# A change to a kernel

A Trainium2 kernel in raw Bass. Each change is traced through the code before it is run; then its result is given, and at the end why.

## The inputs

From the reference program:

~~~python
D_MODEL = 2048
BATCH = 1
SEQ = 256
DEPTH = 1
CHUNK = 64
H_A = 8
DK_A = 128
DV_A = 128
D_A = H_A * DK_A
H_B = 8
DH_B = 128
D_B = H_B * DH_B
N_PAST_CHUNKS = 8
BAND = N_PAST_CHUNKS + 1
REL_FUTURE = CHUNK - 1
REL_PAST = 2 * CHUNK - 1
N_REL = REL_FUTURE + REL_PAST + 1
D_FF = -(-8 * D_MODEL // (3 * 256)) * 256
N_IN = 4 * D_A + 3 * D_B + 2 * D_MODEL
EPS = 1e-6
N_MIXERS = 3
EXPAND = 2
D_INNER = EXPAND * D_MODEL
CHUNK_2 = 128
A_GROUPS = 8
A_GROUP_DIM = D_INNER // A_GROUPS
B_GROUPS = 8
B_GROUP_DIM = D_INNER // B_GROUPS
POOL_WINDOWS = (2, 4, 8, 16)
C_GROUPS = len(POOL_WINDOWS)
C_GROUP_DIM = D_INNER // C_GROUPS
_drawn_inputs = setup_inputs
def setup_inputs(seed=0):
    out = dict(first_inputs(seed))
    for name, value in second_inputs(seed + 1).items():
        if name != "x":
            out[name + "_2"] = value
    return out
def setup_inputs(seed=0):
    import zlib
    import numpy as np
    out = dict(_drawn_inputs(seed))
    spreads = {}
    factors = {'b_gate': 8.0,
     'norm_mix': 5.113,
     'norm_ffn': 15.246,
     'hgrn_lb_logits': 2.679,
     'hgrn_out_gain': 7.382,
     'q_gain': 8.0,
     'k_gain': 8.0,
     'rel_bias': 22.373,
     'a_v_gain_2': 59.624,
     'a_norm_2': 8.0,
     'a_b_s_2': 8.0}
    for name, (base, spread) in spreads.items():
        noise = np.random.default_rng([zlib.crc32(name.encode()), seed]).standard_normal(out[name].shape)
        drawn = base * np.exp(spread * noise) if base else spread * noise
        out[name] = __import__('jax').numpy.asarray(drawn.astype(out[name].dtype))
    for name, factor in factors.items():
        out[name] = (out[name] * factor).astype(out[name].dtype)
    return out
~~~

## The kernel

This version passes the check below. Parts that the changes do not touch are left out, as marked.

~~~python
from contextlib import ExitStack
import concourse.bass as bass
from concourse import mybir
ALU = mybir.AluOpType
ACT = mybir.ActivationFunctionType
F32 = mybir.dt.float32
F32R = mybir.dt.float32r
AX_X = mybir.AxisListType.X
P = 128
T = 256
TB = T // P
D = 2048
DT = D // P
H = 8
DH = 128
DM = H * DH
CHUNK = 64
N_REL = 191
REL_FUTURE = CHUNK - 1
FF = 5632
FT = FF // P
E2 = 4096
ET = E2 // P
G = 8
EPS = 1e-6
NEG = -3.0e38
LN_MIN = 2.0 ** -64
NB = 512
UK = 2
RING = 4
LEVELS = 8
MASKED = 7
EXT = 384
class Segment:
    def __init__(self, weights, form, steps, rows, first, stride, operand):
        self.w, self.form, self.steps, self.units = weights, form, steps, rows // (UK * P)
        self.first, self.stride = first, stride
        self.operand = operand
        self.pair = 2 * self.units
        assert self.pair % RING == 0
class Chain:
    def __init__(self, eng, sem):
        self.eng, self.sem, self.base, self.step, self.at = eng, sem, 0, 0, 0
    def value(self):
        return self.at + self.base if not self.step else self.step[0] * self.step[1] + (self.base + self.at)
    def link(self, instruction):
        instruction.then_inc(self.sem, 1)
        self.at += 1
        self.eng.wait_ge(self.sem, self.value())
    def enter(self, i, per):
        self.base, self.at, self.step = self.base + self.at, 0, (i, per)
    def leave(self, steps):
        assert self.at == self.step[1], (self.at, self.step[1])
        self.base, self.at, self.step = self.base + steps * self.step[1], 0, 0
def build(nc, x, w_in, b_gate, norm_mix, norm_ffn, lb_logits, out_gain, q_gain, k_gain, rel_bias,
# ... lines 56 to 58 left out
    with ctx:
        top = [(nc.sbuf_base + 63) // 64 * 64]
        def at(name, shape, offset, dt=F32):
            return nc.alloc_sbuf_tensor_at(name, [P] + shape, dt, offset=offset)
        def size(shape):
            n = 4
            for s in shape:
                n *= s
            return n
        def new(name, shape, dt=F32):
            offset = top[0]
            top[0] += (size(shape) + 31) // 32 * 32
            return at(name, shape, offset, dt)
# ... lines 72 to 82 left out
        KB = 1024
        qf = at("qf", [2 * H, T], shared)
        q_a = qf[:, 0:H]
        f_a = qf[:, H:2 * H]
        g_a = at("g_a", [3, H, T], shared + 16 * KB)
        q_b, k_b = g_a[:, 1], g_a[:, 2]
# ... lines 89 to 110 left out
        wide = new("wide", [LEVELS, T])
        wide4 = wide[:].rearrange("p a t -> p (a t)")
# ... lines 113 to 116 left out
        part = at("part", [T], scan_at)
        ident = new("ident", [P])
        flip = new("flip", [P])
        ones = new("ones", [P])
# ... lines 121 to 127 left out
        total = new("total", [T])
# ... lines 129 to 138 left out
        eps_c, gq_c = small[:, 0:1], small[:, 1:2]
# ... lines 140 to 147 left out
        gp = ctx.enter_context(nc.psum_tensor("gp", [P, 2, 2, NB], F32))
        mx = ctx.enter_context(nc.psum_tensor("mx", [P, 4, NB], F32))
        ext = nc.dram_tensor("ext", [H, EXT], F32, kind="Internal").ap()
        hankel = nc.dram_tensor("hankel", [H, P, T], F32, kind="Internal").ap()
        def sem(name):
            return ctx.enter_context(nc.semaphore(name))
# ... lines 154 to 173 left out
        xn_ready = sem("xn_ready")
        turned = sem("turned")
        turned_out = sem("turned_out")
        vec_t = sem("vec_t")
        vec_ready = sem("vec_ready")
        lb_exp = sem("lb_exp")
        lb_max = sem("lb_max")
        sums = sem("sums")
        sums2 = sem("sums2")
        rstd_ready = sem("rstd_ready")
        evac_a = sem("evac_a")
        evac_v = sem("evac_v")
        sig_ready = sem("sig_ready")
        pre_ready = sem("pre_ready")
        ln_ready = sem("ln_ready")
        z_ready = sem("z_ready")
        e_ready = sem("e_ready")
        qk_ready = sem("qk_ready")
        prod_done = sem("prod_done")
        p_ready = sem("p_ready")
        cross_copied = sem("cross_copied")
        v_ready = sem("v_ready")
        head_ready = sem("head_ready")
        pv_done = sem("pv_done")
        o_copied = sem("o_copied")
        sq_ready = sem("sq_ready")
        ms_done = sem("ms_done")
        factors_used = sem("factors_used")
        qk_normed = sem("qk_normed")
        norm_part = sem("norm_part")
        hank_in = sem("hank_in")
        s_done = sem("s_done")
        max_done = sem("max_done")
        exp_done = sem("exp_done")
        pn_ready = sem("pn_ready")
        pt_done = sem("pt_done")
        pt_copied = sem("pt_copied")
        ws_in = sem("ws_in")
        bs_in = sem("bs_in")
        ws_turned = sem("ws_turned")
        ws_ready = sem("ws_ready")
        sv_done = sem("sv_done")
        sv_used = sem("sv_used")
        v_one_in = sem("v_one_in")
        y_f32 = sem("y_f32")
        fin_turned = sem("fin_turned")
        fin_copied = sem("fin_copied")
        gain_in = sem("gain_in")
        out_ready = sem("out_ready")
        out_done = sem("out_done")
        a_op, ff_op, y_op = (a_hi, a_lo), (ff_hi, ff_lo), (y_hi, y_lo)
        ya_op, m_op = (ya_hi, ya_lo), (m_hi, m_lo)
        S = [
            Segment(w_in, "T", 2, D, (0, NB), 2 * NB, a_op),
            Segment(w_in, "N", 2, D, (2 * DM, 2 * DM + NB), 4 * DM, a_op),
            Segment(w_in, "T", 3, D, (3 * DM, 3 * DM + NB), 2 * NB, a_op),
            Segment(w_in, "T", 4, D, (7 * DM, 7 * DM + NB), 2 * NB, a_op),
            Segment(w_proj_a, "T", 2, DM, (0, NB), 2 * NB, ya_op),
            Segment(w_proj_b, "T", 2, DM, (0, NB), 2 * NB, a_op),
            Segment(w_out, "T", 2, D, (0, NB), 2 * NB, m_op),
            Segment(w_ffn_in, "T", FF // NB, D, (0, FF), NB, a_op),
            Segment(w_ffn_out, "T", 2, FF, (0, NB), 2 * NB, ff_op),
            Segment(a_w_in, "N", 4, D, (E2, E2 + NB), 2 * NB, a_op),
            Segment(a_w_in, "T", G, D, (0, 2 * E2), NB, a_op),
            Segment(a_w_out, "N", 2, E2, (0, NB), 2 * NB, y_op),
        ]
        QF, IV, GQK, GATES, PROJ_A, PROJ_B, OUT, FFN_IN, FFN_OUT, V_IN, UG_IN, Y_OUT = range(len(S))
# ... lines 241 to 244 left out
        OPS = {QF: DT, PROJ_A: H, PROJ_B: H, OUT: DT, FFN_IN: DT, FFN_OUT: FT, V_IN: DT, Y_OUT: ET}
# ... lines 246 to 249 left out
        def after(k, i, units):
            return i * S[k].pair + (unit0[k] + units)
        block = ctx.enter_context(nc.Block())
        @block.sync
        def _(sp):
            for b in range(TB):
                sp.dma_start(x_tok[:, b], x[b * P:(b + 1) * P, :]).then_inc(x_in[b], 16)
            def load(k, i):
                s = S[k]
                for j in range(s.pair):
                    if (k, i) != (0, 0) or j >= RING:
                        sp.wait_ge(lo_ready, after(k, i, j + 1 - RING))
                    u = j % s.units
                    c = s.first[j // s.units]
                    src = s.w[u * UK * P:(u + 1) * UK * P, bass.ds(i * s.stride + c, NB)]
                    sp.dma_start(raw[:, j % RING], src.rearrange("(k p) n -> p k n", p=P)).then_inc(
                        raw_in[j % RING], 16)
            load(0, 0)
# ... lines 268 to 279 left out
        def _(pool):
# ... lines 281 to 303 left out
            def weigh(h, buf):
                pool.wait_ge(e_ready, h + 1)
                pool.tensor_copy(key_head[buf][:], keys[:, bass.ds(h, 1)].rearrange("p a t -> p (a t)")).then_inc(head_ready, 1)
                for l in range(LEVELS):
                    w = 1 << l
                    two = decay[buf][:, l].rearrange("p (b h j) -> p b h j", h=2, j=w)
                    qh = q_a[:, bass.ds(h, 1)].rearrange("p a (b h j) -> p (a b) h j", h=2, j=w)
                    kh = keys[:, bass.ds(h, 1)].rearrange("p a (b h j) -> p (a b) h j", h=2, j=w)
                    pool.tensor_tensor(two[:, :, 1, :], two[:, :, 1, :], qh[:, :, 1, :], ALU.mult)
                    last = pool.tensor_tensor(two[:, :, 0, :], two[:, :, 0, :], kh[:, :, 0, :], ALU.mult)
                last.then_inc(qk_ready, 1)
            def head_values(h, which):
                pool.wait_ge(pv_done, h + (H * which + 1))
                pool.tensor_copy(v_head[:], val[:, which, :, bass.ds(h * DH, DH)]).then_inc(v_ready, 1)
            pool.wait_ge(pre_ready, 2)
            weigh(0, 0)
# ... lines 320 to 327 left out
            head_values(H - 1, 0)
            pool.wait_ge(qk_normed, 1)
            pool.wait_ge(hankel_out, 16)
            with pool.Fori(0, H) as h:
# ... lines 332 to 343 left out
        def _(act):
            own = Chain(act, act_self)
            def split(slot, use, used):
                act.wait_ge(raw_in[slot], use)
                if used is not None:
                    act.wait_ge(unit_used, used)
                act.activation(w_hi[:, slot], raw[:, slot], ACT.Copy).then_inc(hi_ready, 1)
            def step(k, i, evac, last=False, mid=None):
                s = S[k]
                for j in range(s.pair):
                    if not (last and j >= s.pair - RING):
                        n = unit0[k] + RING + j
                        split(j % RING, i * (16 * s.pair // RING) + 16 * (n // RING + 1),
                              after(k, i, j + 1))
                    if j % s.units == s.units - 1:
                        b = j // s.units
                        act.wait_ge(unit_used, after(k, i, j + 1))
                        evac(i, b)
                    if mid is not None:
                        mid(i, j)
            def run(k, evac, per=0, final=False, mid=None, begin=0, end=None):
                steps = (S[k].steps if end is None else end) - final
                if steps - begin == 1 and not final:
                    step(k, begin, evac, mid=mid)
                    return
                with act.Fori(begin, steps) as i:
                    own.enter(i - begin if begin else i, per)
                    step(k, i, evac, mid=mid)
                    own.leave(steps - begin)
                if final:
                    step(k, steps, evac, last=True)
            def none(i, b):
                pass
# ... lines 377 to 379 left out
            for which, r, src, n in rows:
                act.dma_start(vec_rows[r:r + n, which], src.rearrange("(r n) -> r n", n=P)).then_inc(vec_in, 16)
            act.dma_start(p_t[0:H, REL_FUTURE + 1:REL_FUTURE + 1 + N_REL], rel_bias).then_inc(rel_in, 16)
            act.wait_ge(ones_set, 1)
# ... lines 384 to 388 left out
            for c in range(2):
                for b in range(TB):
                    if c:
                        act.wait_ge(turned, 4)
                    act.activation(wide4[:, b * D // 2:(b + 1) * D // 2], x_tok[:, b, c * D // 2:(c + 1) * D // 2],
                                   ACT.Copy, scale=rx[:, b:b + 1]).then_inc(xn_ready, 1)
                for g in range(4 * c, 4 * c + 4):
                    for m in (2 * g, 2 * g + 1):
# ... lines 397 to 399 left out
                        act.activation(a_hi[:, m], mx[:, g % 4, (m % 2) * T:(m % 2 + 1) * T], ACT.Copy,
                                       scale=col(GAIN_MIX + m)).then_inc(op_hi, 1)
            for n in range(RING):
                split(n, 16, None)
# ... lines 404 to 408 left out
            act.activation(lbw[:, 2:4], lbw[:, 2:4], ACT.Exp).then_inc(lb_exp, 1)
            def copy_out(dst):
                def evac(i, b):
                    act.activation(dst(i, b), gp[:, b], ACT.Copy).then_inc(bank_free[b], 1)
                return evac
            act.sem_inc(o_copied, 1)
            act.sem_inc(exp_done, 1)
            run(QF, copy_out(lambda i, b: qf[:, bass.ds(i * 8 + 4 * b, 4)].rearrange("p (a c) t -> p a (c t)", a=2)))
            def copied(k):
                for b in range(2):
                    act.wait_ge(bank_free[b], 1 + block0[k + 1] // 2)
            def decay_exp(h, buf):
                act.wait_ge(z_ready, h + 1)
                act.activation(decay[buf][:], decay[buf][:], ACT.Exp).then_inc(e_ready, 1)
            def hgrn_first(i, j):
                if j == 0:
                    copied(QF)
                    act.activation(wide[:], q_a, ACT.Sigmoid).then_inc(sig_ready, 1)
                if j == 1:
                    act.activation(f_a, f_a, ACT.Sigmoid).then_inc(sig_ready, 1)
                if j == 4:
                    act.wait_ge(pre_ready, 1)
                    act.activation(f_a, f_a, ACT.Ln).then_inc(ln_ready, 1)
                if j == 11:
                    decay_exp(0, 0)
            val_out = copy_out(lambda i, b: val[:, bass.ds(i, 1), :, b * NB:(b + 1) * NB].rearrange("p a b n -> p (a b) n"))
            run(IV, val_out, mid=hgrn_first, end=1)
            run(IV, val_out, begin=1)
            def cross_copy(h):
                act.wait_ge(prod_done, h * 3 + 4)
                act.wait_ge(pv_done, h + 1)
                act.activation(p_t[:, P:2 * P], mx[:, 3, 0:P], ACT.Copy).then_inc(cross_copied, 1)
            def hgrn(i, j):
                h, u, b = i * 2 + j // 8, j % 8, j // 8
                if u == 2 and not (isinstance(i, int) and b == 1):
                    decay_exp(h + 1, 1 - b)
                if u == 4:
                    cross_copy(h)
                if u == 6:
                    act.wait_ge(pv_done, h + 2)
                    act.activation(q_a[:, bass.ds(h, 1)].rearrange("p a t -> p (a t)"), mx[:, 3, T:2 * T], ACT.Copy).then_inc(o_copied, 1)
            run(GQK, copy_out(lambda i, b: g_a[:, bass.ds(i, 1), 4 * b:4 * b + 4].rearrange("p a (b c) t -> p (a b) (c t)", c=2)), mid=hgrn)
            def rms(dst, src, dim):
                act.activation(dst, src, ACT.Sqrt, scale=1.0 / dim, bias=eps_c).then_inc(rstd_ready, 1)
            def gate_out(i, b):
                for m in range(4):
                    ins = act.activation(gates[:, bass.ds(i * 8 + (4 * b + m), 1)].rearrange("p a t -> p (a t)"),
                                         gp[:, b, m // 2, (m % 2) * T:(m % 2 + 1) * T], ACT.Sigmoid,
                                         bias=vec[:, 0, bass.ds(i * 8 + (B_GATE + 4 * b + m), 1)])
                ins.then_inc(bank_free[b], 1)
            def hgrn_end(i, j):
                hgrn(i + 3, j)
            def norms(i, j):
                for r, src in enumerate((q_a, q_b, k_b)):
                    if j == 5 * r:
                        copied(GQK)
                        act.wait_ge(o_copied, H + 1)
                        if r:
                            act.wait_ge(factors_used, r)
                        act.activation(wide[:], src, ACT.Square).then_inc(sq_ready, 1)
                    if j == 5 * r + 2:
                        act.wait_ge(ms_done, r + 1)
                        rms(wide4, mx[:].rearrange("p a n -> p (a n)"), DH)
                if j == 3:
                    act.activation(keys[:], g_a[:, 0], ACT.Sigmoid).then_inc(sig_ready, 1)
                if j == 8:
                    act.wait_ge(y_f32, 1)
                    act.activation(ya_hi[:], q_a, ACT.Copy).then_inc(op_hi, H)
            def attention(i, j):
                h, u = (i - 2) * 4 + j // 4, j % 4
                if u == 0:
                    act.wait_ge(max_done, h + 1)
                    act.activation(p_n[:, 0:P], mx[:, 0, 0:P], ACT.Exp, bias=mneg[:, 0:1], accum_out=psum_[:, 0:1])
                    act.activation(p_n[:, P:3 * P], mx[:, 0, P:3 * P], ACT.Exp, bias=mneg[:, 1:2],
                                   accum_out=psum_[:, 1:2]).then_inc(exp_done, 1)
                if u == 2:
                    act.wait_ge(pt_done, h + 1)
                    act.activation(p_t[:], mx[:, 1, 0:3 * P], ACT.Copy).then_inc(pt_copied, 1)
                if u == 3:
                    act.wait_ge(pv_done, h + (H + 2))
                    act.activation(g_a[:, 1, bass.ds(h, 1)].rearrange("p a t -> p (a t)"), mx[:, 3, T:2 * T], ACT.Copy).then_inc(o_copied, 1)
            run(GATES, gate_out, mid=hgrn_end, end=1)
            run(GATES, gate_out, mid=norms, begin=1, end=2)
            run(GATES, gate_out, mid=attention, begin=2)
            act.wait_ge(unit_used, unit0[PROJ_A])
            act.wait_ge(o_copied, 2 * H + 1)
            for c in range(2):
                act.activation(a_hi[:, 4 * c:4 * c + 4], q_b[:, 4 * c:4 * c + 4], ACT.Copy).then_inc(op_hi, 4)
            run(PROJ_A, none)
            def merged(i, b):
                act.wait_ge(evac_v, i * 2 + (b + 1))
                act.activation(m_hi[:, bass.ds(i * 8 + 4 * b, 4)], gates[:, bass.ds(i * 8 + 4 * b, 4)], ACT.Copy).then_inc(op_hi, 4)
            run(PROJ_B, merged)
            def residual(r, gain):
                def evac(i, b):
                    act.wait_ge(evac_v, i * 2 + (5 + 4 * r + b))
                    for m in range(4):
                        ins = act.activation(a_hi[:, bass.ds(i * 8 + (4 * b + m), 1)], x_t[:, bass.ds(i * 8 + (4 * b + m), 1)],
                                             ACT.Copy, scale=vec[:, 0, bass.ds(i * 8 + (gain + 4 * b + m), 1)])
                    ins.then_inc(op_hi, 4)
                    act.activation(wide[:, 0:4], x_t[:, bass.ds(i * 8 + 4 * b, 4)], ACT.Square).then_inc(sq_ready, 1)
                return evac
            def norm_root(i, j):
                if j == 2:
                    act.wait_ge(ms_done, 4)
                    rms(rstd[:, 0], mx[:, 2, 0:T], D)
            run(OUT, residual(0, GAIN_FFN))
            def ffn(i, b):
                if b == 0:
                    act.wait_ge(bank_free[0], i + (block0[FFN_IN] // 2 + 2))
                    act.activation(wide[:, 0:4], wide[:, 0:4], ACT.Silu).then_inc(gated, 1)
                else:
                    act.wait_ge(y_f32, i + 2)
                    act.activation(ff_hi[:, bass.ds(i * 4, 4)], wide[:, 4:8], ACT.Copy).then_inc(op_hi, 4)
            run(FFN_IN, ffn, mid=norm_root, end=1)
            run(FFN_IN, ffn, begin=1)
            run(FFN_OUT, residual(1, GAIN_A))
            def v_first(i, j):
                if j == 2:
                    act.wait_ge(ms_done, 6)
                    rms(rstd[:, 0], mx[:, 2, 0:T], D)
                    rms(r_tok, mx[:, 3, 0:TB], D)
                if j == 6:
                    act.wait_ge(scale_ready, 1)
            def v_out(i, b):
                for t in range(TB):
                    dst = v_g[:, bass.ds(i * 2 + b, 1), t].rearrange("p a n -> p (a n)")
                    own.link(act.activation(dst, gp[:, b, t], ACT.Gelu_apprx_tanh, scale=r_tok[:, t:t + 1]))
                for t in range(TB):
                    dst = v_g[:, bass.ds(i * 2 + b, 1), t].rearrange("p a n -> p (a n)")
                    ins = act.activation(wide4[:, t * NB:(t + 1) * NB], dst, ACT.Square,
                                         accum_out=ssv[:, t, bass.ds(i * 2 + b, 1)])
                own.link(ins)
                act.sem_inc(bank_free[b], 1)
# ... lines 543 to 547 left out
            def ug(i, b):
                if b == 0:
                    act.wait_ge(bank_free[0], i + (block0[UG_IN] // 2 + 2))
                    act.activation(u_act[:], u_act[:], ACT.Gelu_apprx_tanh).then_inc(gated, 1)
                else:
                    act.wait_ge(bank_free[1], i + (block0[UG_IN] // 2 + 2))
                    act.activation(g_act[:], g_act[:], ACT.Silu).then_inc(gated, 1)
                    act.wait_ge(y_f32, i + (2 + S[FFN_IN].steps))
                    act.activation(y_hi[:, bass.ds(i * 4, 4)], y_one[:], ACT.Copy).then_inc(op_hi, 4)
            run(UG_IN, ug)
            def x_turned(i, j):
                g = j - 1
                if 0 <= g < 8:
                    act.wait_ge(fin_turned, g + 1)
                    b, c = g // 4, g % 4
                    act.activation(x_fin[:, b, c * NB:(c + 1) * NB], mx[:, g % 4], ACT.Copy).then_inc(fin_copied, 1)
            def fin(i, b):
                for t in range(TB):
                    if t == 0:
                        act.wait_ge(evac_v, i * 2 + (13 + b))
                    own.link(act.activation(wide4[:, 0:NB], x_fin[:, t, bass.ds(i * 2 * NB + b * NB, NB)], ACT.Square,
                                            accum_out=ssf[:, t, bass.ds(i * 2 + b, 1)]))
            run(Y_OUT, fin, per=4, final=True, mid=x_turned)
            act.sem_inc(sums, 1)
            act.wait_ge(sums2, 2)
            rms(rf, tot, D)
        @block.vector
        def _(dve):
            own = Chain(dve, dve_self)
            def split(slot, n):
                dve.wait_ge(hi_ready, n)
                dve.tensor_tensor(w_lo[:, slot], raw[:, slot], w_hi[:, slot], ALU.subtract).then_inc(lo_ready, 1)
            def step(k, i, evac, last=False, mid=None):
                s = S[k]
                for j in range(s.pair):
                    if not (last and j >= s.pair - RING):
                        split(j % RING, after(k, i, RING + j + 1))
                    if j % s.units == s.units - 1:
                        b = j // s.units
                        dve.wait_ge(unit_used, after(k, i, j + 1))
                        evac(i, b)
                    if mid is not None:
                        mid(i, j)
            def run(k, evac, per=0, final=False, mid=None, begin=0, end=None):
                steps = (S[k].steps if end is None else end) - final
                if steps - begin == 1 and not final:
                    step(k, begin, evac, mid=mid)
                    return
                with dve.Fori(begin, steps) as i:
                    own.enter(i - begin if begin else i, per)
                    step(k, i, evac, mid=mid)
                    own.leave(steps - begin)
                if final:
                    step(k, steps, evac, last=True)
            def none(i, b):
                pass
            dve.memset(small[:, 0:1], EPS)
            dve.memset(gp[:, 0, 0, 0:1], 0.0).then_inc(bank_free[0], 1)
            dve.memset(gp[:, 1, 0, 0:1], 0.0).then_inc(bank_free[1], 1)
            dve.memset(ones[:], 1.0).then_inc(ones_set, 1)
            dve.wait_ge(rel_in, 16)
            dve.tensor_copy(ext_sb[:, 0:REL_FUTURE + 1], ext_sb[:, REL_FUTURE + 1:REL_FUTURE + 2].broadcast_to([H, REL_FUTURE + 1]))
            e = REL_FUTURE + 1 + N_REL
            dve.tensor_copy(ext_sb[:, e:EXT], ext_sb[:, e - 1:e].broadcast_to([H, EXT - e])).then_inc(ext_made, 1)
            dve.wait_ge(vec_t, 1)
            own.link(dve.tensor_copy(vec[:, 0, 0:ROWS0], mx[:, 0, 0:ROWS0]))
            own.link(dve.tensor_copy(vec[:, 1, 0:ROWS1], mx[:, 1, 0:ROWS1]))
            dve.tensor_scalar(gq_c, vec[:, 1, Q_GAIN:Q_GAIN + 1], DH ** -0.5, None, ALU.mult).then_inc(vec_ready, 1)
            for g in range(8):
                for m in (2 * g, 2 * g + 1):
                    dve.wait_ge(op_hi, 2 * g + 2)
                    dve.scalar_tensor_tensor(out=a_lo[:, m], in0=mx[:, g % 4, (m % 2) * T:(m % 2 + 1) * T],
                                             scalar=col(GAIN_MIX + m), in1=a_hi[:, m].bitcast(F32), op0=ALU.mult,
                                             op1=ALU.subtract).then_inc(op_ready, 1)
            for n in range(RING):
                split(n, n + 1)
            l0, l1 = vec[:, 1, LB0:LB0 + H], vec[:, 1, LB1:LB1 + H]
            own.link(dve.tensor_tensor(lbw[:, 0], l0, l1, ALU.max))
            dve.tensor_tensor(lbw[:, 2], l0, lbw[:, 0], ALU.subtract)
            dve.tensor_tensor(lbw[:, 3], l1, lbw[:, 0], ALU.subtract).then_inc(lb_max, 1)
            dve.wait_ge(lb_exp, 1)
            own.link(dve.tensor_tensor(lbw[:, 0], lbw[:, 2], lbw[:, 3], ALU.add))
            own.link(dve.reciprocal(lbw[:, 1], lbw[:, 0]))
            own.link(dve.tensor_tensor(lbw[:, 4], lbw[:, 2], lbw[:, 1], ALU.mult))
            own.link(dve.tensor_scalar(lbw[:, 5], lbw[:, 4], -1.0, 1.0, ALU.mult, ALU.add))
            dve.sem_inc(p_ready, 1)
            dve.sem_inc(sv_used, 1)
            run(QF, none)
            def decays(h, buf, part_):
# ... lines 637 to 639 left out
                for l in range(4 * part_, 4 * part_ + 4 - part_):
                    w = 1 << l
                    b4 = scan[:].rearrange("p (b h j) -> p b h j", h=2, j=w)
                    z4 = out_[:, l].rearrange("p (b h j) -> p b h j", h=2, j=w)
                    ref = b4[:, :, 0, w - 1:w].broadcast_to([P, T // (2 * w), w])
                    if w < CHUNK:
                        dve.tensor_tensor(z4[:, :, 1, :], b4[:, :, 1, :], ref, ALU.subtract)
                    else:
                        dve.tensor_copy(z4[:, :, 1, :], b4[:, :, 1, :])
                    dve.tensor_tensor(z4[:, :, 0, :], ref, b4[:, :, 0, :], ALU.subtract)
                if part_ == 1:
                    z, c1, c2, c3 = out_[:, LEVELS - 1], CHUNK, 2 * CHUNK, 3 * CHUNK
                    dve.tensor_scalar(z[:, c1:c2], scan[:, c1:c2], scan[:, c2 - 1:c2], -1.0, ALU.subtract, ALU.mult)
                    dve.tensor_copy(z[:, c2:c3], scan[:, c2:c3])
                    dve.tensor_scalar(z[:, c3:T], scan[:, c3:T], scan[:, c3 - 1:c3], None, ALU.add)
                    own.link(dve.tensor_scalar(z[:, 0:c1], scan[:, 0:c1], scan[:, c1 - 1:c1], -1.0, ALU.subtract, ALU.mult))
                    dve.tensor_scalar(z[:, 0:c1], z[:, 0:c1], scan[:, c2 - 1:c2], None, ALU.add).then_inc(z_ready, 1)
            def sums_within(h):
                lf = f_a[:, bass.ds(h, 1)].rearrange("p a t -> p (a t)")
                for c in range(T // CHUNK):
                    c0, c1 = c * CHUNK, (c + 1) * CHUNK
                    ins = dve.tensor_tensor_scan(scan[:, c0:c1], ones[:, 0:CHUNK], lf[:, c0:c1], 0.0, ALU.mult, ALU.add)
                own.link(ins)
            def scores(h, b):
                dve.wait_ge(prod_done, h * 3 + (b + 2))
                dve.wait_ge(pv_done, h + 1)
                part8 = mx[:, 0:2].rearrange("p a n -> p (a n)")
                own.link(dve.tensor_tensor(masked[:].rearrange("p l t -> p (l t)"), part8[:, 0:MASKED * P],
                                           masks[:].rearrange("p l t -> p (l t)"), ALU.mult))
                dst = p_t[:, 2 * b * P:(2 * b + 1) * P]
                own.link(dve.tensor_reduce(dst, masked[:].rearrange("p l t -> p t l"), AX_X, ALU.add))
                dve.tensor_tensor(dst[0:CHUNK, CHUNK:P], dst[0:CHUNK, CHUNK:P],
                                  part8[0:CHUNK, MASKED * P:MASKED * P + CHUNK], ALU.add).then_inc(p_ready, 1)
            def hgrn_first(i, j):
                if j == 1:
                    dve.wait_ge(sig_ready, 2)
                    for h in range(H):
                        ins = dve.tensor_scalar(f_a[:, h], f_a[:, h], lbw[:, 5, h:h + 1], lbw[:, 4, h:h + 1], ALU.mult, ALU.add)
                    own.link(ins)
                if j == 2:
                    own.link(dve.tensor_scalar(keys[:], f_a, -1.0, 1.0, ALU.mult, ALU.add))
                if j == 3:
                    dve.tensor_scalar(f_a, f_a, LN_MIN, None, ALU.max).then_inc(pre_ready, 1)
                if j == 5:
                    dve.tensor_tensor(q_a, q_a, wide[:], ALU.mult).then_inc(pre_ready, 1)
                    dve.wait_ge(consts, 2 + MASKED)
                    dve.wait_ge(ln_ready, 1)
                    dve.wait_ge(pre_ready, 2)
                if j in (7, 8):
                    decays(0, 0, j - 7)
            run(IV, none, mid=hgrn_first, end=1)
            run(IV, none, begin=1)
            def hgrn(i, j):
                h, u, b = i * 2 + j // 8, j % 8, j // 8
                if u in (0, 1) and not (isinstance(i, int) and b == 1):
                    if u == 0:
                        dve.wait_ge(prod_done, h * 3 + 1)
                    decays(h + 1, 1 - b, u)
                if u in (2, 4):
                    scores(h, u // 2 - 1)
            run(GQK, none, per=12, mid=hgrn)
            def hgrn_end(i, j):
                hgrn(i + 3, j)
            def norms(i, j):
                flat = lambda a: a.rearrange("p h t -> p (h t)")
                for r, src in enumerate((q_a, q_b, k_b)):
                    two = j - (5 * r + 2)
                    if 0 <= two < 4:
                        dve.wait_ge(rstd_ready, r + 1)
                        heads = slice(2 * two, 2 * two + 2)
                        own.link(dve.reciprocal(wide[:, heads], wide[:, heads]))
                        if r == 0:
                            for h in (2 * two, 2 * two + 1):
                                ins = dve.scalar_tensor_tensor(out=src[:, h], in0=src[:, h], scalar=vec[:, 1, OUT_GAIN + h:OUT_GAIN + h + 1],
                                                               in1=wide[:, h], op0=ALU.mult, op1=ALU.mult)
                        else:
                            gain = gq_c if r == 1 else vec[:, 1, K_GAIN:K_GAIN + 1]
                            ins = dve.scalar_tensor_tensor(out=flat(src[:, heads]), in0=flat(src[:, heads]), scalar=gain,
                                                           in1=flat(wide[:, heads]), op0=ALU.mult, op1=ALU.mult)
                        if two == 3:
                            ins.then_inc(factors_used if r < 2 else qk_normed, 1)
                if j == 6:
                    dve.wait_ge(sig_ready, 3)
                    own.link(dve.tensor_tensor(keys[:], keys[:], g_a[:, 0], ALU.mult))
                if j == 7:
                    dve.wait_ge(factors_used, 1)
                    dve.tensor_tensor(q_a, q_a, keys[:], ALU.mult).then_inc(y_f32, 1)
                if j == 9:
                    dve.wait_ge(op_hi, op0[PROJ_A] + H)
                    dve.tensor_tensor(ya_lo[:], q_a, ya_hi[:].bitcast(F32), ALU.subtract).then_inc(op_ready, H)
            def attention(i, j):
                h, u = (i - 2) * 4 + j // 4, j % 4
                if u == 0:
                    dve.wait_ge(s_done, h + 2)
                    s3 = mx[:, 0, 0:3 * P]
                    hidden = mx[0:CHUNK, 0, 0:3 * P].rearrange("p (a n) -> p a n", n=P)[:, 0:3:2, CHUNK:P]
                    own.link(dve.memset(hidden, NEG))
                    dve.tensor_reduce(mpos[:, 0:1], s3[:, 0:P], AX_X, ALU.max)
                    own.link(dve.tensor_reduce(mpos[:, 1:2], s3[:, P:3 * P], AX_X, ALU.max))
                    dve.tensor_scalar(mneg, mpos, -1.0, None, ALU.mult).then_inc(max_done, 1)
                if u == 1:
                    dve.wait_ge(exp_done, h + 2)
                    own.link(dve.reciprocal(rsum, psum_))
                    dve.tensor_scalar(p_n[:, 0:P], p_n[:, 0:P], rsum[:, 0:1], None, ALU.mult)
                    dve.tensor_scalar(p_n[:, P:3 * P], p_n[:, P:3 * P], rsum[:, 1:2], None, ALU.mult).then_inc(pn_ready, 1)
            run(GATES, none, mid=hgrn_end, end=1)
            run(GATES, none, mid=norms, begin=1, end=2)
            run(GATES, none, per=12, mid=attention, begin=2)
            for c in range(2):
                dve.wait_ge(op_hi, op0[PROJ_B] + 4 * c + 4)
                dve.tensor_tensor(a_lo[:, 4 * c:4 * c + 4], q_b[:, 4 * c:4 * c + 4], a_hi[:, 4 * c:4 * c + 4].bitcast(F32),
                                  ALU.subtract).then_inc(op_ready, 4)
            def proj_a(i, b):
                g4 = gates[:, bass.ds(i * 8 + 4 * b, 4)].rearrange("p (a c) t -> p a (c t)", a=2)
                dve.tensor_tensor(g4, gp[:, b], g4, ALU.mult).then_inc(bank_free[b], 1)
            def proj_b(i, b):
                ga = gates[:, bass.ds(i * 8 + 4 * b, 4)].rearrange("p (a c) t -> p a (c t)", a=2)
                gb = gates[:, bass.ds(i * 8 + (DT + 4 * b), 4)].rearrange("p (a c) t -> p a (c t)", a=2)
                own.link(dve.tensor_tensor(gb, gp[:, b], gb, ALU.mult))
                dve.sem_inc(bank_free[b], 1)
                own.link(dve.tensor_tensor(ga, ga, gb, ALU.add))
                dve.sem_inc(evac_v, 1)
                dve.wait_ge(op_hi, i * 8 + (op0[OUT] + 4 * b + 4))
                four = bass.ds(i * 8 + 4 * b, 4)
                dve.tensor_tensor(m_lo[:, four], gates[:, four], m_hi[:, four].bitcast(F32), ALU.subtract).then_inc(op_ready, 4)
            run(PROJ_A, proj_a)
            run(PROJ_B, proj_b, per=4)
            def residual(r, gain, k):
                def evac(i, b):
                    x4 = x_t[:, bass.ds(i * 8 + 4 * b, 4)].rearrange("p (a c) t -> p a (c t)", a=2)
# ... lines 770 to 778 left out
                    ins.then_inc(op_ready, 4)
                    dve.wait_ge(sq_ready, i * 2 + (4 + 4 * r + b))
                    own.link(dve.tensor_reduce(part[:], wide[:, 0:4].rearrange("p m t -> p t m"), AX_X, ALU.add))
                    own.link(dve.tensor_tensor(total[:], total[:], part[:], ALU.add))
                return evac
            def scaled(dst, b):
                dve.tensor_tensor(dst, gp[:, b].rearrange("p a (c t) -> p (a c) t", c=2), rstd[:].broadcast_to([P, 4, T]),
                                  ALU.mult).then_inc(bank_free[b], 1)
            own.link(dve.memset(total[:], 0.0))
            run(OUT, residual(0, GAIN_FFN, FFN_IN), per=6)
            dve.sem_inc(norm_part, 1)
            def norm_inverse(i, j):
                if j == 2:
                    dve.wait_ge(rstd_ready, 4)
                    own.link(dve.reciprocal(rstd[:], rstd[:]))
            def ffn(i, b):
                if b == 0:
                    scaled(wide[:, 0:4], 0)
                    return
                scaled(wide[:, 4:8], 1)
                dve.wait_ge(bank_free[1], i + (block0[FFN_IN] // 2 + 2))
                dve.wait_ge(gated, i + 1)
                own.link(dve.tensor_tensor(wide[:, 4:8], wide[:, 4:8], wide[:, 0:4], ALU.mult))
                dve.sem_inc(y_f32, 1)
                dve.wait_ge(op_hi, i * 4 + (op0[FFN_OUT] + 4))
                dve.tensor_tensor(ff_lo[:, bass.ds(i * 4, 4)], wide[:, 4:8], ff_hi[:, bass.ds(i * 4, 4)].bitcast(F32),
                                  ALU.subtract).then_inc(op_ready, 4)
# ... lines 806 to 810 left out
            def v_first(i, j):
                if j == 2:
                    dve.wait_ge(rstd_ready, 6)
                    own.link(dve.reciprocal(rstd[:], rstd[:]))
                    dve.reciprocal(r_tok, r_tok).then_inc(scale_ready, 1)
            run(V_IN, none, mid=v_first, end=1)
            run(V_IN, none, begin=1)
            dve.wait_ge(sums, 1)
            own.link(dve.tensor_reduce(tot, ssv, AX_X, ALU.add))
            dve.sem_inc(sums2, 1)
            dve.wait_ge(rstd_ready, 7)
            own.link(dve.reciprocal(rv, rv))
            dve.wait_ge(ws_turned, 1)
# ... lines 824 to 852 left out
            def fin(i, b):
                if not isinstance(i, int) and b == 0:
                    dve.wait_ge(fin_copied, 8)
                xf = x_fin[:, :, bass.ds(i * 2 * NB + b * NB, NB)]
                own.link(dve.tensor_tensor(xf, gp[:, b], xf, ALU.add))
                dve.sem_inc(evac_v, 1)
                dve.sem_inc(bank_free[b], 1)
# ... lines 860 to 862 left out
            dve.sem_inc(sums2, 1)
            dve.wait_ge(rstd_ready, 8)
            own.link(dve.reciprocal(rf, rf))
            dve.wait_ge(gain_in, 16)
            for b in range(TB):
                dve.scalar_tensor_tensor(out=x_fin[:, b], in0=x_fin[:, b], scalar=rf[:, b:b + 1], in1=gain_fin[:],
                                         op0=ALU.mult, op1=ALU.mult).then_inc(out_ready, 1)
        @block.tensor
        def _(pe):
# ... lines 872 to 892 left out
            def step(k, i, mid):
                s = S[k]
                for j in range(s.pair):
                    if j % s.units == 0:
                        b = j // s.units
                        pe.wait_ge(bank_free[b], i + (block0[k] // 2 + 1))
                    if k in OPS:
                        pe.wait_ge(op_ready, op0[k] + (j % s.units + 1) * UK)
                    unit(k, i, j)
                    if mid is not None:
                        mid(i, j)
            def run(k, mid=None, begin=0, end=None):
                end = S[k].steps if end is None else end
                if end - begin == 1:
                    step(k, begin, mid)
                    return
                with pe.Fori(begin, end) as i:
                    step(k, i, mid)
            pe.wait_ge(consts, 2)
            pe.wait_ge(vec_in, 16 * 9)
            pe.transpose(mx[:, 0, 0:ROWS0], vec_rows[0:ROWS0, 0], ident[0:ROWS0, 0:ROWS0])
            pe.transpose(mx[:, 1, 0:ROWS1], vec_rows[0:ROWS1, 1], ident[0:ROWS1, 0:ROWS1]).then_inc(vec_t, 1)
            pe.wait_ge(vec_ready, 1)
            for g in range(8):
# ... lines 917 to 938 left out
            def level_products(h, b, buf):
                tb = slice(b * P, (b + 1) * P)
                if b == 0:
                    pe.wait_ge(qk_ready, h + 1)
                pe.wait_ge(p_ready, h * 2 + (b + 1))
                part8 = mx[:, 0:2].rearrange("p a n -> p (a n)")
                pe.matmul(part8[:, 0:P], key_head[buf][:, tb], q_a[:, bass.ds(h, 1), tb].rearrange("p a t -> p (a t)"),
                          start=True, stop=True, skip_group_check=True)
                for l in range(MASKED - 1):
                    pe.matmul(part8[:, (l + 1) * P:(l + 2) * P], decay[buf][:, l, tb], decay[buf][:, l, tb],
                              start=True, stop=True, skip_group_check=True)
                c0 = b * P
                pe.matmul(part8[0:CHUNK, MASKED * P:MASKED * P + CHUNK], decay[buf][:, LEVELS - 2, c0:c0 + CHUNK],
                          decay[buf][:, LEVELS - 2, c0 + CHUNK:c0 + P], start=True, stop=True,
                          skip_group_check=True).then_inc(prod_done, 1)
            def values(h):
                pe.wait_ge(v_ready, h + 1)
                pe.wait_ge(o_copied, h + 1)
                pe.matmul(mx[:, 3, T:2 * T], v_head[:, 0], p_t[:, 0:T], start=True, stop=False, skip_group_check=True)
                pe.matmul(mx[:, 3, T + P:2 * T], v_head[:, 1], p_t[:, T:3 * P], start=False, stop=True,
                          skip_group_check=True).then_inc(pv_done, 1)
            def hgrn(i, j):
                h, u, b = i * 2 + j // 8, j % 8, j // 8
                if u == 1:
                    level_products(h, 0, b)
                if u == 3:
                    level_products(h, 1, b)
                    pe.wait_ge(o_copied, h + 1)
                    pe.matmul(mx[:, 3, 0:P], decay[b][:, LEVELS - 1, 0:P], decay[b][:, LEVELS - 1, P:T], start=True,
                              stop=True, skip_group_check=True).then_inc(prod_done, 1)
                if u == 6:
                    pe.wait_ge(p_ready, h * 2 + 3)
                    pe.wait_ge(cross_copied, h + 1)
                    values(h)
            run(GQK, mid=hgrn)
            def hgrn_end(i, j):
                hgrn(i + 3, j)
            def norms(i, j):
                for r in range(3):
                    if j == 5 * r + 1:
                        pe.wait_ge(sq_ready, r + 1)
                        pe.wait_ge(o_copied, H + 1)
                        for b in range(4):
                            ins = pe.matmul(mx[:, b], ones[:], wide4[:, b * NB:(b + 1) * NB], start=True, stop=True,
                                            skip_group_check=True)
                        ins.then_inc(ms_done, 1)
            def attention(i, j):
                h, u = (i - 2) * 4 + j // 4, j % 4
                if u == 0:
                    if j == 0:
                        pe.wait_ge(qk_normed, 1)
                    pe.wait_ge(hank_in, h * 16 + 16)
                    pe.wait_ge(head_ready, h + (H + 1))
                    pe.wait_ge(exp_done, h + 1)
                    kh = g_a[:, 2, bass.ds(h, 1)].rearrange("p a t -> p (a t)")
                    s_ = mx[:, 0]
                    pe.matmul(s_[:, 0:P], hank[:, 0:P], flip[:], start=True, stop=False, skip_group_check=True)
                    pe.matmul(s_[:, P:2 * P], hank[:, P:T], flip[:], start=False, stop=False, skip_group_check=True)
                    pe.matmul(s_[:, 2 * P:3 * P], hank[:, 0:P], flip[:], start=False, stop=False, skip_group_check=True)
                    pe.matmul(s_[:, 0:P], q_head[:, 0:P], kh[:, 0:P], start=False, stop=True, skip_group_check=True)
                    pe.matmul(s_[:, P:3 * P], q_head[:, P:T], kh, start=False, stop=True,
                              skip_group_check=True).then_inc(s_done, 1)
                if u == 2:
                    pe.wait_ge(pn_ready, h + 1)
                    for c in range(3):
                        ins = pe.transpose(mx[:, 1, c * P:(c + 1) * P], p_n[:, c * P:(c + 1) * P], ident[:])
                    ins.then_inc(pt_done, 1)
                if u == 3:
                    pe.wait_ge(pt_copied, h + 1)
                    values(h + H)
            run(GATES, mid=hgrn_end, end=1)
            run(GATES, mid=norms, begin=1, end=2)
            run(GATES, mid=attention, begin=2)
            run(PROJ_A)
            run(PROJ_B)
            run(OUT)
            def norm_sum(r):
                pe.wait_ge(norm_part, r + 1)
                pe.matmul(mx[:, 2, 0:T], ones[:], total[:], start=True, stop=True, skip_group_check=True).then_inc(ms_done, 1)
            def norm_ffn_sum(i, j):
                if j == 1:
                    norm_sum(0)
# ... lines 1021 to 1023 left out
            def v_first(i, j):
                if j == 1:
                    norm_sum(1)
                    for t in range(TB):
                        ins = pe.matmul(mx[:, 3, t:t + 1], total[:, t * P:(t + 1) * P], ones[:, 0:1], start=True,
                                        stop=True, skip_group_check=True)
                    ins.then_inc(ms_done, 1)
                if j == 6:
                    pe.wait_ge(ws_in, 16)
                    for g in range(G):
                        ins = pe.transpose(mx[:, g // 4, (g % 4) * P:(g % 4 + 1) * P], ws_raw[:, g], ident[:])
                    ins.then_inc(ws_turned, 1)
# ... lines 1036 to 1051 left out
            def x_turn(i, j):
                g = j - 1
                if not 0 <= g < 8:
                    return
                if g == 0:
                    pe.wait_ge(sv_used, G + 1)
                if g >= 4:
                    pe.wait_ge(fin_copied, g - 3)
                b, c = g // 4, g % 4
                for m in range(4):
                    ins = pe.transpose(mx[:, g % 4, m * P:(m + 1) * P], x_t[:, 4 * c + m, b * P:(b + 1) * P], ident[:])
                ins.then_inc(fin_turned, 1)
            run(Y_OUT, mid=x_turn, end=1)
            run(Y_OUT, begin=1)
def kernel(**inputs):
# ... lines 1067 to 1071 left out
    def given(name):
        a = np.ascontiguousarray(inputs[name])
        arrays[name + "_in"] = a
        return nc.dram_tensor(name + "_in", a.shape, F32, kind="ExternalInput").ap()
    one = lambda name: given(name)[0]
    out = nc.dram_tensor("result", [1, T, D], F32, kind="ExternalOutput").ap()
# ... lines 1078 to 1085 left out
~~~

## The check

Each version is built for the chip and then run in the instruction-level simulator with its race detector on. The run must end, and the outputs must be finite and agree with the reference within bounds. A version can fail by a data race, a semaphore race, a deadlock, NaN or inf, wrong values, a read of memory that it has not written, or a refusal by the build. The simulator fills memory that was never written with NaN and refuses most reads of bytes that still belong to an earlier tile.

## Change 1, to the kernel above

~~~diff
--- before.py
+++ after.py
@@ -198,6 +198,8 @@
         o_copied = sem("o_copied")
         sq_ready = sem("sq_ready")
         ms_done = sem("ms_done")
+        factors_ready = sem("factors_ready")
+        factors_spread = sem("factors_spread")
         factors_used = sem("factors_used")
         qk_normed = sem("qk_normed")
         norm_part = sem("norm_part")
@@ -449,26 +451,30 @@
                     act.activation(q_a[:, bass.ds(h, 1)].rearrange("p a t -> p (a t)"), mx[:, 3, T:2 * T], ACT.Copy).then_inc(o_copied, 1)
             run(GQK, copy_out(lambda i, b: g_a[:, bass.ds(i, 1), 4 * b:4 * b + 4].rearrange("p a (b c) t -> p (a b) (c t)", c=2)), mid=hgrn)
             def rms(dst, src, dim):
-                act.activation(dst, src, ACT.Sqrt, scale=1.0 / dim, bias=eps_c).then_inc(rstd_ready, 1)
+                act.activation(dst, src, ACT.Sqrt, scale=1.0 / dim, bias=eps_c[0:dst.shape[0]]).then_inc(rstd_ready, 1)
             def gate_out(i, b):
                 for m in range(4):
                     ins = act.activation(gates[:, bass.ds(i * 8 + (4 * b + m), 1)].rearrange("p a t -> p (a t)"),
                                          gp[:, b, m // 2, (m % 2) * T:(m % 2 + 1) * T], ACT.Sigmoid,
                                          bias=vec[:, 0, bass.ds(i * 8 + (B_GATE + 4 * b + m), 1)])
                 ins.then_inc(bank_free[b], 1)
+            def squares(r):
+                if r:
+                    act.wait_ge(ms_done, r)
+                act.activation(wide[:], (q_a, q_b, k_b)[r], ACT.Square).then_inc(sq_ready, 1)
             def hgrn_end(i, j):
                 hgrn(i + 3, j)
+                if j == 15:
+                    copied(GQK)
+                    act.wait_ge(o_copied, H + 1)
+                    squares(0)
             def norms(i, j):
-                for r, src in enumerate((q_a, q_b, k_b)):
-                    if j == 5 * r:
-                        copied(GQK)
-                        act.wait_ge(o_copied, H + 1)
-                        if r:
-                            act.wait_ge(factors_used, r)
-                        act.activation(wide[:], src, ACT.Square).then_inc(sq_ready, 1)
+                if j in (4, 9):
+                    squares(j // 4)
+                for r in range(3):
                     if j == 5 * r + 2:
                         act.wait_ge(ms_done, r + 1)
-                        rms(wide4, mx[:].rearrange("p a n -> p (a n)"), DH)
+                        rms(part[0:H], mx[0:H, 2, 0:T], DH)
                 if j == 3:
                     act.activation(keys[:], g_a[:, 0], ACT.Sigmoid).then_inc(sig_ready, 1)
                 if j == 8:
@@ -605,6 +611,8 @@
             dve.memset(gp[:, 0, 0, 0:1], 0.0).then_inc(bank_free[0], 1)
             dve.memset(gp[:, 1, 0, 0:1], 0.0).then_inc(bank_free[1], 1)
             dve.memset(ones[:], 1.0).then_inc(ones_set, 1)
+            own.link(dve.memset(total[:], 0.0))
+            dve.memset(total[:, H - 1:H], 1.0)
             dve.wait_ge(rel_in, 16)
             dve.tensor_copy(ext_sb[:, 0:REL_FUTURE + 1], ext_sb[:, REL_FUTURE + 1:REL_FUTURE + 2].broadcast_to([H, REL_FUTURE + 1]))
             e = REL_FUTURE + 1 + N_REL
@@ -703,21 +711,21 @@
             def norms(i, j):
                 flat = lambda a: a.rearrange("p h t -> p (h t)")
                 for r, src in enumerate((q_a, q_b, k_b)):
-                    two = j - (5 * r + 2)
-                    if 0 <= two < 4:
+                    if j == 5 * r + 3:
                         dve.wait_ge(rstd_ready, r + 1)
-                        heads = slice(2 * two, 2 * two + 2)
-                        own.link(dve.reciprocal(wide[:, heads], wide[:, heads]))
+                        dve.reciprocal(part[0:H], part[0:H]).then_inc(factors_ready, 1)
+                    if j == 5 * r + 5:
+                        dve.wait_ge(factors_spread, r + 1)
+                        factors = mx[:].rearrange("p a (c t) -> p (a c) t", c=2)
                         if r == 0:
-                            for h in (2 * two, 2 * two + 1):
+                            for h in range(H):
                                 ins = dve.scalar_tensor_tensor(out=src[:, h], in0=src[:, h], scalar=vec[:, 1, OUT_GAIN + h:OUT_GAIN + h + 1],
-                                                               in1=wide[:, h], op0=ALU.mult, op1=ALU.mult)
+                                                               in1=factors[:, h], op0=ALU.mult, op1=ALU.mult)
                         else:
                             gain = gq_c if r == 1 else vec[:, 1, K_GAIN:K_GAIN + 1]
-                            ins = dve.scalar_tensor_tensor(out=flat(src[:, heads]), in0=flat(src[:, heads]), scalar=gain,
-                                                           in1=flat(wide[:, heads]), op0=ALU.mult, op1=ALU.mult)
-                        if two == 3:
-                            ins.then_inc(factors_used if r < 2 else qk_normed, 1)
+                            ins = dve.scalar_tensor_tensor(out=flat(src), in0=flat(src), scalar=gain,
+                                                           in1=mx[:].rearrange("p a n -> p (a n)"), op0=ALU.mult, op1=ALU.mult)
+                        ins.then_inc(factors_used if r < 2 else qk_normed, 1)
                 if j == 6:
                     dve.wait_ge(sig_ready, 3)
                     own.link(dve.tensor_tensor(keys[:], keys[:], g_a[:, 0], ALU.mult))
@@ -977,11 +985,18 @@
                 for r in range(3):
                     if j == 5 * r + 1:
                         pe.wait_ge(sq_ready, r + 1)
-                        pe.wait_ge(o_copied, H + 1)
-                        for b in range(4):
-                            ins = pe.matmul(mx[:, b], ones[:], wide4[:, b * NB:(b + 1) * NB], start=True, stop=True,
-                                            skip_group_check=True)
+                        if r:
+                            pe.wait_ge(factors_used, r)
+                        for h in range(H):
+                            ins = pe.matmul(mx[0:H, 2, 0:T], total[:, H - 1 - h:2 * H - 1 - h], wide[:, h], start=h == 0,
+                                            stop=h == H - 1, skip_group_check=True)
                         ins.then_inc(ms_done, 1)
+                    if j == 5 * r + 4:
+                        pe.wait_ge(factors_ready, r + 1)
+                        for h in range(H):
+                            ins = pe.matmul(mx[:, h // 2, (h % 2) * T:(h % 2 + 1) * T], ident[0:H, h:h + 1].broadcast_to([H, P]),
+                                            part[0:H], start=h % 2 == 0, stop=h % 2 == 1, skip_group_check=True)
+                        ins.then_inc(factors_spread, 1)
             def attention(i, j):
                 h, u = (i - 2) * 4 + j // 4, j % 4
                 if u == 0:
~~~

### Trace

1. The diff, hunk by hunk.
- Semaphores: adds `factors_ready` and `factors_spread`.
- Scalar `rms`: the bias becomes `eps_c[0:dst.shape[0]]`.
- Scalar `squares(r)`: writes `wide`. It is called at j=15 of `hgrn_end` and at j=4 and 9 of `norms`. `rms` now writes `part[0:H]` from `mx[0:H, 2, 0:T]`.
- Vector start: zeroes `total` and sets column 7 to 1.
- Vector `norms`: reciprocal on `part[0:H]` at j=3, 8, 13; multiplies with factors read from `mx` at j=5, 10, 15.
- Tensor `norms`: eight matmuls into bank 2 of `mx` at j=1, 6, 11; eight into banks 0-3 at j=4, 9, 14. The `o_copied` wait goes and a `factors_used` wait comes in.

2. Bias slice. Does `eps_c[0:dst.shape[0]]` fit every caller? `part[0:H]` gives 8 partitions, bias [8, 1]. The others, such as `rstd[:, 0]`, `r_tok` and `rf`, are full-height views as used, so the slice stays [128, 1]. `eps_c` is itself a slice of `small`, and such views are sliced again elsewhere (`q_a[:, bass.ds(h, 1)]`). This closes.

3. The selector in `total`. `own.link(dve.memset(total[:], 0.0))` puts a self-wait before `dve.memset(total[:, H - 1:H], 1.0)`, so the overlapping writes are ordered. For head h the stationary slice is `total[:, 7-h:15-h]`: h=0 takes columns 7..14, h=3 columns 4..11, h=7 columns 0..7. The one sits at relative column 7-(7-h) = h each time, so row h of the output receives the sum over partitions of `wide[:, h]` and the other rows receive zero. Stationary [128, 8], moving [128, 256], output [8, 256] in half a bank: legal.
Who else touches `total` first? It comes from `new`; the printed uses begin at `own.link(dve.memset(total[:], 0.0))` before OUT. That memset follows the Vector wait `factors_spread >= 3`, which Tensor raises after its last selector read. The first read at GATES step 1 comes behind many Vector increments, such as `z_ready`, that Tensor's chain depends on.

4. Accumulation flags. In bank 2, `start=h == 0` clears the bank in quadrant 0 and writes columns 0..255; h=1..7 add on the same columns. No other group opens in between. In the spread, head 0 starts bank 0 and writes columns 0..255. Head 1 has start False and writes columns 256..511, whose bits head 0's start cleared, so it overwrites. The Trainium skill's PSUM page states that a start clears the bits of the whole 2 KiB bank in the quadrants written, and a clear bit means overwrite. Heads 2..7 repeat this in banks 1..3. Stale data therefore cannot be added.

5. Spread operands. `ident[0:H, h:h+1].broadcast_to([H, P])` is [8, 128], with row h all ones and other rows zero. `part[0:H]` is [8, 256]. Output [p, t] = `part[h, t]` on all 128 partitions. Both operands start at partition 0 with K=8. The broadcast repeats only a read in the free dimension; partitions still step by one row. All eight rows of `part` are written, so no 0×NaN arises from unwritten rows.

6. Vector operands. `factors` merges (a, c) with strides 512 and 256, giving head h at bank h//2, half h%2, which matches step 5. `scalar_tensor_tensor` has in0 in SBUF and in1 in PSUM: one PSUM tensor input, which is legal, and the output goes to SBUF. For r=1, 2 the flat [128, 2048] order agrees with head-major `q_b` and `k_b`. The arithmetic remains 1/sqrt(sum/128 + eps), times gain.

7. `wide` hazards. `squares(0)` at j=15 waits for `copied(GQK)` and `o_copied >= 9`. The initial increment plus eight heads gives 9, the eighth at j=14 (h=7, u=6), so the wait is satisfiable and `q_a` is complete. Could `wide` share bytes with `decay`? Those allocations are partly left out. In any case head 7's level products and values finished before the copy at o_copied 9. `squares(1)` waits `ms_done >= 1`, raised when Tensor finished reading `wide`; `squares(2)` waits 2. Indices 4//4=1 and 9//4=2 are right. Vector no longer reads `wide` here, so dropping the Scalar `factors_used` wait exposes nothing: `squares(1)` reads `q_b`, which Vector rewrites only at j=10. `q_b` itself was covered by `copied(GQK)`.

8. `part` hazards. `part` sits at `scan_at`. Does Scalar's j=2 write meet live `scan` reads? The last `decays` is for head 7; its final instruction raises `z_ready`, and Scalar waited on `z_ready` 8 in `decay_exp`. Other tenants at that address fall in omitted lines, so nothing is claimed about them. Across r: Scalar writes for r=1 after `ms_done` 2, which Tensor raises after the r=0 spread (matmuls complete in program order) and after `factors_used` 1. Vector's reciprocal waits `rstd_ready`; Tensor's spread waits `factors_ready`.

9. Banks of `mx`. Is the deleted Tensor wait `o_copied >= H+1` missed? `sq_ready` 1 is raised by Scalar after its own wait for o_copied 9, so bank 3's read is over before Tensor's j=1. Vector's score reads of banks 0-1 ended before `p_ready`, on which `values(7)` depends. At j=4, bank 2 was read by the root; `rstd_ready` to reciprocal to `factors_ready` orders the rewrite. At j=6, Tensor waits `factors_used` 1, after Vector's j=5 multiplies. Round three uses 2 in the same way. Attention waits `qk_normed` before writing bank 0. No bank collision is left.

10. Deadlock, with the split lag. Vector at j needs Scalar's split j, which needs Tensor's unit j. Tensor's unit j needs Vector's split from j-4.
- Tensor j=1 mid needs `sq_ready` 1, given in the previous step. Scalar j=2 gives the root.
- Vector j=3 needs unit 3, independent of Tensor's j=4 mid; it raises `factors_ready` 1.
- Tensor j=4 mid passes. Vector j=5 needs unit 5, after that mid; it finds `factors_spread` 1 and raises `factors_used` 1.
- Tensor j=6 needs `sq_ready` 2 (Scalar j=4) and `factors_used` 1, then Scalar j=7, Vector j=8, Tensor j=9, Vector j=10.
- Last: Tensor j=11, Scalar j=12, Vector j=13, Tensor j=14, Vector j=15.
The side path holds: Scalar j=3 raises `sig_ready` 3, Vector j=7 has `factors_used` 1 and raises `y_f32`, Scalar j=8 reads it, Vector j=9 sees `op_hi`. No edge points backward.

11. Counts. `sq_ready`, `ms_done` and `rstd_ready` still reach 3 here, so later waits for 4 and up hold. `factors_used` reaches 2 and `qk_normed` 1. Removed `own.link` calls lie in the single-step GATES run, outside any `Fori`, where `Chain` counts as it goes; the added one at the start is also outside.
Same-engine reads: `q_a` at j=5 is read at j=7 behind `factors_used` 1.

12. Weighing. No fault was found. The riskiest new access is the spread overwriting bank 2 and the others while they are shared; `pe.wait_ge(factors_ready, r + 1)` and `pe.wait_ge(factors_used, r)` close it. The residual doubt is the unprinted sharing at `scan_at` and the builder's acceptance of a stationary operand with step 0. The forecast is a pass.

Verdict before the run: it passes the check (chance of passing: 88 in 100).

### Result

The version passed the check.

## Why change 1 passed

A near version was refused by the build:

~~~text
AssertionError: activation bias partition size mismatch: AP[0] has 128 partitions, AP[1] has 8 partitions
  line 369, in run: step(k, begin, evac, mid=mid)
  line 365, in step: mid(i, j)
  line 477, in norms: rms(part[0:H], mx[0:H, 2, 0:T], DH)
  line 454, in rms: act.activation(dst, src, ACT.Sqrt, scale=1.0 / dim, bias=eps_c).then_inc(rstd_ready, 1)
~~~

From that version to this one:

~~~diff
--- before.py
+++ after.py
@@ -452,5 +452,5 @@
             run(GQK, copy_out(lambda i, b: g_a[:, bass.ds(i, 1), 4 * b:4 * b + 4].rearrange("p a (b c) t -> p (a b) (c t)", c=2)), mid=hgrn)
             def rms(dst, src, dim):
-                act.activation(dst, src, ACT.Sqrt, scale=1.0 / dim, bias=eps_c).then_inc(rstd_ready, 1)
+                act.activation(dst, src, ACT.Sqrt, scale=1.0 / dim, bias=eps_c[0:dst.shape[0]]).then_inc(rstd_ready, 1)
             def gate_out(i, b):
                 for m in range(4):
~~~

The easiest place to break was the shape of the new root. The old `rms(wide4, ...)` worked on 128 partitions; `rms(part[0:H], mx[0:H, 2, 0:T], DH)` has input and output of 8, because each selector `total[:, H - 1 - h:2 * H - 1 - h]` puts head h's sum in row h. The bias `eps_c` is `small[:, 0:1]`, 128 partitions. The near version passed it whole and the builder refused: "AP[0] has 128 partitions, AP[1] has 8 partitions". `bias=eps_c[0:dst.shape[0]]` makes it 8 here and leaves 128 for full-height calls. The deciding rule, that a bias must match the activation's partitions, comes from the message.

The rest holds in the code. `squares(0)` runs after `act.wait_ge(o_copied, H + 1)`, so `sq_ready` covers the wait removed on TensorE. `factors_ready` is raised after bank 2's sums have been read, so the spread may overwrite them, and `factors_used` holds back the next sums until VectorE has read the factors. In each bank of the spread the even head's `start` clears the bits, so the odd head overwrites its own columns; that rule is from the Trainium skill's PSUM page. Running on a chip: not run.

The trace in hindsight. The forecast was right. Step 2 decided it: `part[0:H]` gives 8 partitions, so the bias slice is [8, 1], and full-height callers keep [128, 1]; the near version's refusal confirms that this slice is needed. Steps 3, 4, 9 and 10 close selector, flags, banks and ordering, and their counts hold on recounting. Step 8 left the other tenants at `scan_at` open because lines are left out, and step 12 doubted the stationary operand with step 0. The pass settles that the builder accepts that operand and that the simulator found no clash at `scan_at`; neither was run on a chip.

To carry over. When a change narrows an activation's input and output to fewer partitions, check that its per-partition bias is cut to the same count at every caller of a shared helper.
